# A change to a kernel

A Trainium2 kernel in raw Bass. Each change is traced through the code before it is run; then its result is given, and at the end why.

## The inputs

From the reference program:

~~~python
D_MODEL = 1024
BATCH = 1
SEQ = 256
DEPTH = 2
MEM_LEN = 256
HEAD_DIM = 64
N_SELF_HEADS = 12
N_KV_HEADS_SWA = 3
N_CROSS_HEADS = 4
SWA_WINDOW = 128
BLOCK = 128
ROPE_THETA = 10000.0
D_FF = 3584
N_EXPERTS = 8
TOP_K = 2
RMS_EPS = 1e-6
N_MIXERS = 2
MAX_START = 4096
SELF_W = N_SELF_HEADS * HEAD_DIM
KV_W_SWA = N_KV_HEADS_SWA * HEAD_DIM
CROSS_W = N_CROSS_HEADS * HEAD_DIM
IN_W_SWA = SELF_W + 2 * KV_W_SWA + CROSS_W
IN_W_SB = 3 * SELF_W + CROSS_W
MIX_W = SELF_W + CROSS_W
kernel_name = "hybrid_swa_stickbreak_memx_moe"
_drawn_inputs = setup_inputs
def setup_inputs(seed: int = 0) -> dict:
    key = jax.random.key(seed)
    ks = jax.random.split(key, 32)
    f32 = jnp.float32
    def nrm(k, shape, fan_in):
        return jax.random.normal(k, shape, f32) * (fan_in ** -0.5)
    def gain(k):
        return 1.0 + 0.05 * jax.random.normal(k, (D_MODEL,), f32)
    x = jax.random.normal(ks[0], (BATCH, SEQ, D_MODEL), f32)
    mem = jax.random.normal(ks[1], (BATCH, MEM_LEN, D_MODEL), f32)
    start = jax.random.randint(ks[2], (BATCH, 1), 0, MAX_START, dtype=jnp.int32)
    positions = start + jnp.arange(SEQ, dtype=jnp.int32)[None, :]
    return {
        "x": x,
        "mem": mem,
        "positions": positions,
        "l0_attn_pre_g": gain(ks[3]),
        "l0_mem_g": gain(ks[4]),
        "l0_w_in": nrm(ks[5], (D_MODEL, IN_W_SWA), D_MODEL),
        "l0_w_mem_kv": nrm(ks[6], (D_MODEL, 2 * CROSS_W), D_MODEL),
        "l0_sinks": 0.5 * jax.random.normal(ks[7], (N_SELF_HEADS,), f32),
        "l0_w_out": nrm(ks[8], (MIX_W, D_MODEL), MIX_W),
        "l0_attn_post_g": gain(ks[9]),
        "l0_ffn_pre_g": gain(ks[10]),
        "l0_w_gate": nrm(ks[11], (D_MODEL, D_FF), D_MODEL),
        "l0_w_up": nrm(ks[12], (D_MODEL, D_FF), D_MODEL),
        "l0_w_down": nrm(ks[13], (D_FF, D_MODEL), D_FF),
        "l0_ffn_post_g": gain(ks[14]),
        "l1_attn_pre_g": gain(ks[15]),
        "l1_mem_g": gain(ks[16]),
        "l1_w_in": nrm(ks[17], (D_MODEL, IN_W_SB), D_MODEL),
        "l1_w_mem_kv": nrm(ks[18], (D_MODEL, 2 * CROSS_W), D_MODEL),
        "l1_w_out": nrm(ks[19], (MIX_W, D_MODEL), MIX_W),
        "l1_attn_post_g": gain(ks[20]),
        "l1_ffn_pre_g": gain(ks[21]),
        "l1_w_router": nrm(ks[22], (D_MODEL, N_EXPERTS), D_MODEL),
        "l1_w_gate": nrm(ks[23], (N_EXPERTS, D_MODEL, D_FF), D_MODEL),
        "l1_w_up": nrm(ks[24], (N_EXPERTS, D_MODEL, D_FF), D_MODEL),
        "l1_w_down": nrm(ks[25], (N_EXPERTS, D_FF, D_MODEL), D_FF),
        "l1_ffn_post_g": gain(ks[26]),
    }
def setup_inputs(seed=0):
    import zlib
    import numpy as np
    out = dict(_drawn_inputs(seed))
    spreads = {}
    factors = {'l1_mem_g': 8.0}
    for name, (base, spread) in spreads.items():
        noise = np.random.default_rng([zlib.crc32(name.encode()), seed]).standard_normal(out[name].shape)
        drawn = base * np.exp(spread * noise) if base else spread * noise
        out[name] = __import__('jax').numpy.asarray(drawn.astype(out[name].dtype))
    for name, factor in factors.items():
        out[name] = (out[name] * factor).astype(out[name].dtype)
    return out
~~~

## The kernel

This version passes the check below. Parts that the changes do not touch are left out, as marked.

~~~python
from contextlib import ExitStack
import concourse.bass as bass
from concourse import mybir
P = 128
D = 1024
KD = D // P
S = 256
NT = S // P
HD = 64
NH = 12
NKV = 3
NC = 4
# ... lines 13 to 19 left out
CAP = 96
# ... lines 21 to 25 left out
EPS = 1e-6
# ... lines 27 to 55 left out
NORMS = ["l0_mem_g", "l0_attn_pre_g", "l0_attn_post_g", "l0_ffn_pre_g", "l1_mem_g", "l0_ffn_post_g",
         "l1_attn_pre_g", "l1_attn_post_g", "l1_ffn_pre_g", "l1_ffn_post_g"]
MEM0, PRE0, POST0, FPRE0, MEM1, FPOST0, PRE1, POST1, FPRE1, FPOST1 = range(len(NORMS))
NORM_ORDER = [(MEM0, 0), (MEM0, 1), (PRE0, 0), (PRE0, 1), (POST0, 0), (FPRE0, 0), (POST0, 1), (FPRE0, 1),
              (MEM1, 0), (MEM1, 1), (FPOST0, 0), (PRE1, 0), (FPOST0, 1), (PRE1, 1),
              (POST1, 0), (FPRE1, 0), (POST1, 1), (FPRE1, 1), (FPOST1, 0), (FPOST1, 1)]
NORM_COUNT = {x: n + 1 for n, x in enumerate(NORM_ORDER)}
NG = 2
PAIRS = (4, 5, 0, 1, 2, 3)
PAIR_COUNT = {p: n + 1 for n, p in enumerate(PAIRS)}
PAIR_BEFORE = {p: PAIRS[n - 2] for n, p in enumerate(PAIRS) if n >= 2}
MIX1 = (6, 4)
STORES = (((0, D),), ((0, D // 2), (D // 2, D)))
G = 32
NGRP = CAP // G
QUAD = P // G
FB_E = (1536, 2048)
FF_E = (0, 1536)
RING = 28672
class Banks:
# ... lines 76 to 78 left out
        self.at = {}
# ... lines 80 to 82 left out
        self.at[label] = (bank, n + 1)
        return self.drained[bank], n
    def full(self, label):
        bank, n = self.at[label]
        return self.filled[bank], n
    def empty(self, label):
        bank, n = self.at[label]
# ... lines 90 to 94 left out
def trunk(nc, t):
    with ExitStack() as ctx:
        def sb(name, shape, dt=F32):
            return ctx.enter_context(nc.sbuf_tensor(name, shape, dt))
        def sem(name):
            return ctx.enter_context(nc.semaphore(name))
        with ExitStack() as low:
            raw = low.enter_context(nc.sbuf_tensor("raw", [P, RAW, PW], F32))
            w_hi = low.enter_context(nc.sbuf_tensor("w_hi", [P, CUT, PW], F32R))
            w_lo = low.enter_context(nc.sbuf_tensor("w_lo", [P, CUT, PW], F32R))
            x_hi = low.enter_context(nc.sbuf_tensor("x_hi", [P, KD, S], F32R))
            x_lo = low.enter_context(nc.sbuf_tensor("x_lo", [P, KD, S], F32R))
        ring = sb("ring", [P, RING])
# ... lines 108 to 123 stand in the diff
        ones = sb("ones", [P, P])
        band_b = sb("band_b", [P, 2 * P], BF16)
        ident_b = sb("ident_b", [P, P], BF16)
# ... lines 127 to 129 left out
        before = work[:, P:2 * P]
# ... lines 131 to 137 left out
        sinks = sb("sinks", [P, NH])
        nsinks = sb("nsinks", [P, NH])
        mhalf = sb("mhalf", [P, 1])
# ... lines 141 to 146 stand in the diff
        esink = sb("esink", [P, NU, 4])
        recip = sb("recip", [P, NU, 4])
        wr = sb("wr", [P, KD, NE])
# ... lines 150 to 162 left out
        second = rank
# ... lines 164 to 179 left out
        psum = ctx.enter_context(nc.psum_tensor("psum", [P, 8, 512], F32))
# ... lines 181 to 184 left out
        probsT1 = xn[:, :, :].rearrange("p u (b h k q) -> p u b h k q", b=2, h=2, k=2)
        rope_q = xn[:, 0, :].rearrange("p (u c) -> p u c", u=2)
        rope_a = xn[:, 1, 0:512]
        rope_b = xn[:, 1, 512:1024]
        soft = memb[:, :, :].rearrange("p t d -> p (t d)")[:, 0:1536].rearrange("p (u b c) -> p u b c", u=2, b=2)
        stick = xn[:, :, :].rearrange("p t d -> p (t d)")[:, 0:1536].rearrange("p (u b c) -> p u b c", u=2, b=2)
# ... lines 191 to 195 left out
        qcT = mixT[:, 6:8, :]
        kdup = mixT[:, 0:3, :].rearrange("p k s -> p (k s)").rearrange("p (t g u c) -> p t g u c", t=NT, g=NKV, u=2)
        act0 = work[:, 0:1024].rearrange("p (t c) -> p t c", t=2)
        hid0 = work[:, 1024:3072].rearrange("p (u t c) -> p u t c", u=2, t=NT)
        act_e = memb[:, :, :].rearrange("p t d -> p (t d)")
# ... lines 201 to 203 left out
        picked_flat = reg_a[:, 1152:1152 + KD * CAP]
# ... lines 205 to 209 left out
        pick = work[:, 2560:2816].rearrange("p (t s) -> p t s", t=NT)
        x_rows = work[:, 3072:3072 + NGRP * D // QUAD]
        row_parts = [x[0:1, :, :].rearrange("p u c -> p (u c)") for x in (h_hi, h_lo)]
# ... lines 213 to 219 stand in the diff
        part0, part1 = xn, memb
        rows = mixT[:, :, :].rearrange("p (t a) s -> p t (a s)", t=NT)
        spare = reg_a[:, :].rearrange("p (t d) -> p t d", t=NT)
        xs = nc.dram_tensor("xs", (S, D), F32, kind="Internal").ap()
        xs_q = xs.rearrange("s (j m) -> (s j) m", j=QUAD)
        ys = nc.dram_tensor("ys", (SLOTS + P, D), F32, kind="Internal").ap()
# ... lines 226 to 234 left out
        def bank(b, lo=0, hi=512):
            return psum[:, b, lo:hi]
# ... lines 237 to 247 left out
        gain_in = [sem(f"gain{i}_in") for i in range(NG)]
        consts, ident_ok = sem("consts"), sem("ident_ok")
        summed, rstd_ok, scaled, added = sem("summed"), sem("rstd_ok"), sem("scaled"), sem("added")
        act_chain, dve_chain, pool_chain = sem("act_chain"), sem("dve_chain"), sem("pool_chain")
        angles, sines = sem("angles"), sem("sines")
        roped = sem("roped")
        max_ok, norm_ok = sem("max_ok"), sem("norm_ok")
# ... lines 255 to 260 stand in the diff
        stored = sem("stored")
        slots_ok = sem("slots_ok")
        rows_ok, gap_raw, scaled_rows = sem("rows_ok"), sem("gap_raw"), sem("scaled_rows")
        rows_out, blank_ok, entries_ok = sem("rows_out"), sem("blank_ok"), sem("entries_ok")
        moved, table_back, table_ok = sem("moved"), sem("table_back"), sem("table_ok")
        rows_in, index_ok = sem("rows_in"), sem("index_ok")
# ... lines 267 to 272 stand in the diff
        gate_out, up_out, turned_ok = sem("gate_out"), sem("up_out"), sem("turned_ok")
        y_out, y_low_ok, y_mid, y_rows = sem("y_out"), sem("y_low_ok"), sem("y_mid"), sem("y_rows")
        picked_ok, pickT_ok = sem("picked_ok"), sem("pickT_ok")
        bk = Banks(filled, drained)
        def cols(w, lo, hi):
            w = w.rearrange("(k p) n -> p k n", p=P)
            return [w[:, 4 * half:4 * half + 4, lo:hi] for half in range(2)]
# ... lines 280 to 286 left out
        place = {x: n for n, x in enumerate(pieces)}
# ... lines 288 to 293 left out
        for lo, hi in IN0:
            loads += cols(t["l0_w_in"], lo, hi)
        for lo in (0, 512):
# ... lines 297 to 312 left out
        class Piece:
# ... lines 314 to 317 left out
            def source(self, e):
                lo, hi = FF_E[self.blk], FF_E[self.blk] + FB_E[self.blk]
# ... lines 320 to 351 left out
        def cut0_parts(i):
            lo, hi = CUT0_COLS[i]
            return [x[:, CUT0_SLOT[i], lo:hi] for x in (w_hi, w_lo)]
        def cut0_raw(i):
            lo, hi = CUT0_COLS[i]
# ... lines 357 to 373 left out
        def _(pe):
# ... lines 375 to 394 left out
            def turn(norm, tag, banks, tiles=range(NT), src=xn):
                for tt in tiles:
                    pe.wait_ge(scaled, NORM_COUNT[norm, tt])
# ... lines 398 to 488 left out
            def scores(u, layer, i, tt, q, k, keys):
                lo, hi = keys
# ... lines 491 to 873 left out
            def keep_running(n):
                pe.wait_ge(drained[1], bk.count[1])
                for _ in range(n):
                    pe.matmul(bank(1), h_hi[:, 0, 0:P], h_hi[:, 1, :],
# ... lines 878 to 880 left out
            def router_rows(tt, b):
                for k in range(KD):
# ... lines 883 to 886 left out
                    ins = pe.matmul(bank(b, 0, 12 * NE).rearrange("p (n e) -> p n e", e=NE),
                                    xT[:, k, tt * P:(tt + 1) * P],
                                    wr[:, k, :].unsqueeze(1).to_broadcast((P, 12, NE)),
                                    start=(k == 0), stop=(k == KD - 1))
                end(ins, ("logits", tt))
            turn(FPRE1, "f1T", (2, 3), [0])
# ... lines 893 to 895 left out
            for hf in range(2):
                if hf == 0:
                    pe.wait_ge(half_ok, 1)
                else:
                    pe.wait_ge(scaled, NORM_COUNT[FPRE1, 1])
                label = ("f1T", 1, hf)
                begin(label, 6 + hf)
                for c in range(4):
                    k = 4 * hf + c
                    ins = pe.transpose(bank(6 + hf, c * P, (c + 1) * P), xn[:, 1, k * P:(k + 1) * P], ident[:, :])
# ... lines 906 to 912 left out
            pe.matmul(bank(5, NE, 2 * NE), ones_b[:, :], chosen_b[:, 0, :], start=True, stop=False)
            pe.matmul(bank(5, NE, 2 * NE), before_b[:, :], chosen_b[:, 1, :], start=False, stop=True)
            pe.matmul(bank(5, 2 * NE, 3 * NE), ones_b[:, :], chosen_b[:, 0, :], start=True, stop=False)
# ... lines 916 to 924 stand in the diff
                    for tt in range(NT):
                        ins = pe.matmul(bank(4 + hf, c * CAP, (c + 1) * CAP), rows[:, tt, k * P:(k + 1) * P],
                                        pick[:, tt, 0:CAP], start=(tt == 0), stop=(tt == NT - 1))
# ... lines 928 to 930 left out
            def expert_job(j, last, second_half=None):
# ... lines 932 to 935 left out
                def expert_cols(kind, blk, second_half=None):
                    w = FB_E[blk] // QUAD
                    b0 = 0 if kind == "g" else NGRP
                    for k in range(KD):
# ... lines 940 to 942 left out
                        for g in range(NGRP):
                            for c in range(QUAD):
                                ins = pe.matmul(psum[G * c:G * c + G, b0 + g, 0:w], picked[:, g, k, :],
# ... lines 946 to 948 left out
                def expert_down(blk):
# ... lines 950 to 952 left out
                    for i in range(n):
                        x = landed("d", blk, i).rearrange("p (c n) -> p c n", c=2)
                        first, final = blk == 0 and i == 0, blk == 1 and i == n - 1
                        for c in range(2):
                            for q, (hf, g) in enumerate(((0, 0), (0, 1), (0, 2), (1, 0))):
                                pe.matmul(psum[G * q:G * q + G, 6, :], h[:, g, 2 * i + c, :],
                                          x[:, c, hf * 512:(hf + 1) * 512], start=(first and c == 0),
                                          stop=(final and c == 1), skip_group_check=True)
                        for q, (g, c) in enumerate(((1, 0), (2, 0), (1, 1), (2, 1))):
                            ins = pe.matmul(psum[G * q:G * q + G, 7, :], h[:, g, 2 * i + c, :], x[:, c, 512:1024],
                                            start=first, stop=final, skip_group_check=True)
                        ins.then_inc(eaten, 1)
                def turn_last():
                    pe.wait_ge(pick_last_ok, 1)
                    pe.wait_ge(gate_out, 2 * j + 2)
                    for b in range(2):
                        for tt in range(NT):
                            ins = pe.transpose(bank(0, (NT * b + tt) * P, (NT * b + tt + 1) * P),
                                               pick_last[:, b, tt, :], ident[:, :])
# ... lines 972 to 984 left out
                expert_down(1)
                if not last:
                    return
# ... lines 988 to 1006 stand in the diff
            pe.wait_ge(tables_ok, 1)
            last_job = pe.value_load(job_i[0:1, MAX_OVER + 1:MAX_OVER + 2], min_val=NE - 1, max_val=MAX_JOBS - 1)
            with pe.Fori(NE - 2, last_job) as j:
# ... lines 1010 to 1012 left out
        def _(act):
            links = [0]
            def link(ins):
                links[0] += 1
                ins.then_inc(act_chain, 1)
                act.wait_ge(act_chain, links[0])
            def copy(label, out, src, scale=None):
                act.wait_ge(*bk.full(label))
                act.activation(out, src, ACT.Copy, scale=1.0 if scale is None else scale)\
                    .then_inc(bk.empty_sem(label), 1)
            def square_sum(norm, tt, out, src):
                act.activation(out, src, ACT.Square, accum_out=ssq[:, norm, tt:tt + 1]).then_inc(summed, 1)
# ... lines 1025 to 1029 left out
            def exps(u, i, layer, nk):
                K = nk * P
                if u >= 2 and u != UNITS1[0][0] and u != UNITS1[1][0]:
                    for b in range(2):
                        act.wait_ge(*bk.full(("pT", u - 2, b)))
# ... lines 1035 to 1037 left out
                for b in range(2):
                    for s2 in range(2):
                        h = 2 * s2 + b
                        ins = act.activation(probs[:, u % 2, b, s2, 0:K], bank(2 * (u % 2) + b, s2 * K, (s2 + 1) * K),
                                             ACT.Exp, scale=SCALE, bias=nmax[:, u, h:h + 1],
                                             accum_out=psum_e[:, u, h:h + 1])
# ... lines 1044 to 1069 left out
            def raise_part(label, out, src):
                act.wait_ge(*bk.full(label))
                act.activation(out, src, ACT.Copy).then_inc(part_hi, 1)
            def cut_high(m, n, round_no, free):
# ... lines 1074 to 1076 left out
                act.activation(w_hi[:, m % CUT, :], raw[:, n % RAW, :], ACT.Copy).then_inc(hi_ok, 1)
# ... lines 1078 to 1080 left out
            def cut_high_in(i):
# ... lines 1082 to 1085 left out
                act.activation(cut0_parts(i)[0], cut0_raw(i), ACT.Copy).then_inc(hi_ok, 1)
# ... lines 1087 to 1095 left out
            act.activation(ones_r, ones[0:1, :], ACT.Copy).then_inc(row_hi, 1)
            act.wait_ge(gain_row_in[PRE0], 16)
            act.activation(row_parts[0], gains[0:1, PRE0, :], ACT.Copy).then_inc(row_hi, 1)
# ... lines 1099 to 1102 left out
            for tt in range(NT):
                act.wait_ge(x_in[tt], 16)
                act.wait_ge(*bk.full(("mem0T", tt, 1)))
# ... lines 1106 to 1134 left out
            def post_norm(norm, tt, labels, out):
                for hf in range(2):
                    act.wait_ge(*bk.full(labels + (tt, hf)))
                at = bk.at[labels + (tt, 0)][0]
                square_sum(norm, tt, out[:, tt, :], psum[:, at:at + 2, :].rearrange("p a b -> p (a b)"))
# ... lines 1140 to 1149 left out
            for tt in range(NT):
                act.wait_ge(*bk.full(("f0T", tt, 1)))
                square_sum(MEM1, tt, xn[:, tt, :], memb[:, tt, :])
            for i, (kind, b, half) in enumerate(pieces):
                tt = half
                if kind == "g":
                    label = ("g0", b, tt)
                    act.wait_ge(*bk.full(label))
# ... lines 1158 to 1169 left out
            def cut_high1st(i):
# ... lines 1171 to 1173 left out
                act.activation(cut1_parts(i)[0], raw[:, n % RAW, cut1_cols(i)], ACT.Copy).then_inc(hi_ok, 1)
# ... lines 1175 to 1187 left out
            def log_terms(*pairs):
                for p in pairs:
                    for b in range(2):
                        act.wait_ge(*bk.full(("z", p, b)))
                    if p in PAIR_BEFORE:
                        act.wait_ge(*bk.full(("zc", PAIR_BEFORE[p], 1)))
# ... lines 1194 to 1199 left out
            def stick_exp(p):
                for b in range(2):
                    act.wait_ge(*bk.full(("zc", p, b)))
                if p in PAIR_BEFORE:
                    act.wait_ge(*bk.full(("os", PAIR_BEFORE[p])))
# ... lines 1205 to 1251 left out
            def drain_rows(tt):
                for hf in range(2):
                    label = ("f1T", tt, hf)
                    copy(label, xT[:, 4 * hf:4 * hf + 4, tt * P:(tt + 1) * P],
# ... lines 1256 to 1272 stand in the diff
            act.activation(gate2[:, :, 1:2], gate2[:, :, 0:1], ACT.Exp).then_inc(gexp_ok, 1)
            copy(("pre-gather", 0), picked.rearrange("p g k s -> p k g s")[:, 0:4],
                 bank(4, 0, 4 * CAP).rearrange("p (k g s) -> p k g s", k=4, g=NGRP))
            act.sem_inc(picked_ok, 1)
            act.sem_inc(y_out, 1)
            def expert_job(j, last):
                def gate(blk):
# ... lines 1280 to 1283 left out
                    act.activation(act_e[:, 0:NGRP * w].rearrange("p (g c) -> p g c", g=NGRP),
                                   psum[:, 0:NGRP, 0:w], ACT.Silu).then_inc(gate_out, 1)
                gate(0)
# ... lines 1287 to 1293 stand in the diff
                        act.activation(psum[:, 2 + 2 * tt:4 + 2 * tt, :].rearrange("p a b -> p (a b)"), part0[:, tt, :],
                                       ACT.Copy).then_inc(below_ok, 1)
                    act.wait_ge(gate_ok, 1)
                    act.wait_ge(eaten, NJP * j + NJP)
                    for b in range(2):
                        act.activation(h_hi[:, b, :], bank(6 + b), ACT.Copy, scale=gate_last[:, b:b + 1])\
                            .then_inc(y_hi_ok, 1)
# ... lines 1301 to 1304 left out
                act.activation(y_low[G:2 * G, :], psum[2 * G:3 * G, 7, :], ACT.Copy)
                act.activation(y_low[2 * G:3 * G, :], psum[3 * G:4 * G, 7, :], ACT.Copy)
                act.activation(y_sb[0:G, 512:1024], psum[3 * G:4 * G, 6, :], ACT.Copy).then_inc(y_low_ok, 1)
                act.activation(y_sb[0:CAP, 0:512], psum[0:CAP, 6, :], ACT.Copy,
                               scale=gate_of[0:CAP, bass.ds(j, 1)]).then_inc(y_out, 1)
# ... lines 1310 to 1312 left out
            last_job = act.value_load(job_i[0:1, MAX_OVER + 1:MAX_OVER + 2], min_val=NE - 1, max_val=MAX_JOBS - 1)
            with act.Fori(NE - 2, last_job) as j:
                expert_job(j, False)
# ... lines 1316 to 1323 stand in the diff
            def link(ins):
                links[0] += 1
                ins.then_inc(dve_chain, 1)
                dve.wait_ge(dve_chain, links[0])
            def copy(label, out, src, scale=None):
                dve.wait_ge(*bk.full(label))
                ins = dve.tensor_copy(out, src) if scale is None else \
                    dve.tensor_scalar(out, src, scale, None, ALU.mult)
                ins.then_inc(bk.empty_sem(label), 1)
            def inverse_rms(norm, tt):
                dve.wait_ge(rstd_ok, NORM_COUNT[norm, tt])
            def gain_here(norm, tt):
                if tt == 0:
                    dve.wait_ge(gain_in[norm % NG], 16 * (norm // NG))
            def scale_rows(norm, tt, out, src):
                gain_here(norm, tt)
                inverse_rms(norm, tt)
                ins = dve.scalar_tensor_tensor(out=out, in0=src, scalar=rstd[:, norm, tt:tt + 1],
                                               in1=gains[:, norm % NG, :], op0=ALU.mult, op1=ALU.mult)
                ins.then_inc(scaled, 1)
                dve.wait_ge(scaled, NORM_COUNT[norm, tt])
# ... lines 1345 to 1349 left out
            def add_normed(norm, tt, out, src):
                dve.tensor_tensor(out[:, tt, :], src, gains[:, norm % NG, :], ALU.mult).then_inc(scaled, 1)
                dve.wait_ge(scaled, NORM_COUNT[norm, tt])
                inverse_rms(norm, tt)
                dve.scalar_tensor_tensor(out=hres[:, tt, :], in0=out[:, tt, :], scalar=rstd[:, norm, tt:tt + 1],
                                         in1=hres[:, tt, :], op0=ALU.mult, op1=ALU.add).then_inc(added, 1)
            def post_norm(norm, tt, labels, out):
                at = bk.at[labels + (tt, 0)][0]
                gain_here(norm, tt)
                dve.wait_ge(summed, NORM_COUNT[norm, tt])
                add_normed(norm, tt, out, psum[:, at:at + 2, :].rearrange("p a b -> p (a b)"))
                for hf in range(2):
                    dve.sem_inc(bk.empty_sem(labels + (tt, hf)), 1)
            def pre_norm(norm, tt, src):
                scale_rows(norm, tt, xn[:, tt, :], src[:, tt, :])
            def row_max(u, layer, i, tt, nk):
                K = nk * P
                for b in range(2):
                    dve.wait_ge(*bk.full(("s", u, b)))
# ... lines 1369 to 1375 left out
                else:
                    dve.tensor_scalar(nmax[:, u, :], nmax[:, u, :], -SCALE, None, ALU.mult).then_inc(max_ok, 1)
# ... lines 1378 to 1413 left out
            def lower_turned(tag, tt):
                for hf in range(2):
                    label = (tag, tt, hf)
                    part = (slice(None), slice(4 * hf, 4 * hf + 4), slice(tt * P, (tt + 1) * P))
                    lower_part(label, x_lo[part], bank(bk.at[label][0]).rearrange("p (c s) -> p c s", c=4),
                               x_hi[part])
            def cut_rest_in(i):
                dve.wait_ge(hi_ok, i + 1)
                hi, lo = cut0_parts(i)
                dve.tensor_tensor(lo, cut0_raw(i), hi.bitcast(F32), ALU.subtract).then_inc(lo_ok, 1)
            def scale_first(norm, src):
                b = bk.at["gain", norm, 0][0]
                for hf in range(2):
                    dve.wait_ge(*bk.full(("gain", norm, hf)))
                for tt in range(NT):
                    inverse_rms(norm, tt)
                    dve.scalar_tensor_tensor(out=xn[:, tt, :], in0=src[:, tt, :], scalar=rstd[:, norm, tt:tt + 1],
                                             in1=psum[:, b:b + 2, :].rearrange("p a b -> p (a b)"), op0=ALU.mult,
                                             op1=ALU.mult).then_inc(scaled, 1)
                dve.wait_ge(scaled, NORM_COUNT[norm, NT - 1])
# ... lines 1434 to 1468 left out
            for n, (tag, tt) in enumerate(ROPE):
# ... lines 1470 to 1475 left out
                dve.wait_ge(*bk.full(label))
# ... lines 1477 to 1485 left out
                if tag == "b":
                    dve.wait_ge(*bk.full(("qT", "a", tt)))
# ... lines 1488 to 1514 left out
            for i, (kind, b, half) in enumerate(pieces):
# ... lines 1516 to 1521 left out
                if kind == "u":
                    label = ("u0", b, tt)
                    dve.wait_ge(*bk.empty(("g0", b, tt)))
                    dve.wait_ge(*bk.full(label))
                    dve.tensor_tensor(hid0[:, b % 2, tt, :].rearrange("p (c q) -> p q c", c=CB),
                                      act0[:, tt, :].rearrange("p (q c) -> p q c", c=CB),
                                      bank(bk.at[label][0]).rearrange("p (q c) -> p q c", c=CB),
                                      ALU.mult).then_inc(bk.empty_sem(label), 1)
# ... lines 1530 to 1532 left out
            def cut_rest1st(i):
                n = cut1_load(i)
                dve.wait_ge(hi_ok, BASE1 + i + 1)
                hi, lo = cut1_parts(i)
                dve.tensor_tensor(lo, raw[:, n % RAW, cut1_cols(i)], hi.bitcast(F32), ALU.subtract).then_inc(lo_ok, 1)
# ... lines 1538 to 1567 left out
            def mix_low(u, tt):
                part = [x[:, 1, :].rearrange("p (c s) -> p c s", c=2)[:, :, tt * P:(tt + 1) * P]
# ... lines 1570 to 1572 left out
            def stick_low(p):
                hi, lo = mix1(p, slice(0, S))
# ... lines 1575 to 1618 left out
            def gain_rows(norm, tt, n_added):
                gain_here(norm, tt)
                dve.wait_ge(added, n_added + tt + 1)
                dve.tensor_tensor(xn[:, tt, :], hres[:, tt, :], gains[:, norm % NG, :], ALU.mult).then_inc(scaled, 1)
                dve.wait_ge(scaled, NORM_COUNT[norm, tt])
# ... lines 1624 to 1636 stand in the diff
                                         in1=hres[:, 1, cs], op0=ALU.mult, op1=ALU.add)\
                    .then_inc(half_added if hf == 0 else added, 1)
            for hf, cs in enumerate(halves):
                dve.wait_ge(*((half_added, 1) if hf == 0 else (added, 6)))
                dve.tensor_tensor(xn[:, 1, cs], hres[:, 1, cs], gains[:, FPRE1 % NG, cs], ALU.mult)\
                    .then_inc(half_ok if hf == 0 else scaled, 1)
            dve.wait_ge(scaled, NORM_COUNT[FPRE1, 1])
            for tt in range(NT):
                dve.wait_ge(*bk.full(("logits", tt)))
# ... lines 1646 to 1650 left out
            link(dve.tensor_tensor(mask2[:, :, :, :],
                                   iota_s[:, 0:NE].unsqueeze(1).unsqueeze(1).to_broadcast((P, NT, 2, NE)),
                                   top_i[:, :, 0:2].unsqueeze(3).to_broadcast((P, NT, 2, NE)), ALU.is_equal))
            dve.tensor_tensor(chosen_b[:, :, :], mask2[:, :, 0, :], mask2[:, :, 1, :], ALU.add)\
                .then_inc(chosen_ok, 1)
            link(dve.tensor_tensor(chosen[:, :, :], mask2[:, :, 0, :], mask2[:, :, 1, :], ALU.add))
            dve.tensor_tensor(gate2[:, :, 0:1], top_v[:, :, 1:2], top_v[:, :, 0:1], ALU.subtract).then_inc(gap_raw, 1)
            inverse_rms(FPRE1, NT - 1)
            dve.wait_ge(gap_raw, 1)
            dve.tensor_tensor(gate2[:, :, 0:1], gate2[:, :, 0:1], rstd[:, FPRE1, :].unsqueeze(2), ALU.mult)\
                .then_inc(gap_ok, 1)
            dve.wait_ge(*bk.full(("rank",)))
            dve.tensor_copy(over[:, 0, :], bank(5, 2 * NE, 3 * NE))
            dve.scalar_tensor_tensor(out=rank[:, :, :], in0=bank(5, 0, NT * NE).rearrange("p (t e) -> p t e", t=NT),
                                     scalar=1.0, in1=chosen[:, :, :], op0=ALU.add, op1=ALU.mult)\
# ... lines 1666 to 1671 left out
            link(dve.tensor_scalar(slot_of[:, :, :], rank[:, :, :], -1.0, None, ALU.add))
            link(dve.tensor_scalar(over[:, 1, :], over[:, 0, :], float(CAP), None, ALU.is_gt))
            link(dve.scalar_tensor_tensor(out=over[:, 3, :], in0=over[:, 0, :], scalar=float(2 * CAP),
                                          in1=over[:, 1, :], op0=ALU.is_gt, op1=ALU.add))
            link(dve.tensor_tensor_scan(over[:, 2, :], ones[:, 0:NE], over[:, 3, :], 0.0, ALU.mult, ALU.add))
# ... lines 1677 to 1692 left out
            for tt in range(NT):
                for c in range(2):
                    ins = dve.scalar_tensor_tensor(out=junk8[:, 0:NE], in0=slot_of[:, tt, :], scalar=1.0,
                                                   in1=mask2[:, tt, c, :], op0=ALU.mult, op1=ALU.mult,
                                                   accum_out=row_f[:, tt, c:c + 1])
                    link(ins)
            dve.tensor_copy(row_i[:, :, :], row_f[:, :, :]).then_inc(entries_ok, 1)
            def expert_job(j, last):
                def hidden(blk):
# ... lines 1702 to 1707 left out
                    dve.tensor_tensor(x.rearrange("p (g c r) -> p g c r", g=NGRP, r=G),
                                      act_e[:, 0:NGRP * w].rearrange("p (g r c) -> p g c r", g=NGRP, r=G),
                                      psum[:, NGRP:2 * NGRP, 0:w].rearrange("p g (r c) -> p g c r", r=G),
                                      ALU.mult).then_inc(up_out, 1)
# ... lines 1712 to 1720 left out
                if last:
                    gate = gate_of[:, bass.ds(j, 1)]
                    dve.tensor_copy(gate_last[0:CAP, 0:1], gate[0:CAP])
                    dve.tensor_copy(gate_last[CAP:P, 0:1], gate[0:G])
# ... lines 1725 to 1729 left out
                    for b in range(2):
                        dve.wait_ge(y_hi_ok, b + 1)
                        dve.scalar_tensor_tensor(out=h_lo[:, b, :], in0=bank(6 + b), scalar=gate_last[:, b:b + 1],
                                                 in1=h_hi[:, b, :].bitcast(F32), op0=ALU.mult, op1=ALU.subtract)\
                            .then_inc(y_lo_ok, 1)
                    return
                dve.wait_ge(y_low_ok, j + 1)
                for g in (1, 2):
                    ins = dve.tensor_tensor(y_sb[G * g:G * g + G, 512:1024], psum[G * (g - 1):G * g, 7, :],
                                            y_low[G * g:G * g + G, :], ALU.add)
                ins.then_inc(y_mid, 1)
                dve.wait_ge(y_mid, j + 2)
                dve.tensor_scalar(y_sb[0:CAP, 512:1024], y_sb[0:CAP, 512:1024], gate_of[0:CAP, bass.ds(j, 1)], None,
                                  ALU.mult).then_inc(y_rows, 1)
            for j in range(NE - 2):
                expert_job(j, False)
            dve.wait_ge(tables_ok, 1)
            last_job = dve.value_load(job_i[0:1, MAX_OVER + 1:MAX_OVER + 2], min_val=NE - 1, max_val=MAX_JOBS - 1)
            with dve.Fori(NE - 2, last_job) as j:
# ... lines 1749 to 1764 stand in the diff
            def link(ins):
                links[0] += 1
                ins.then_inc(pool_chain, 1)
                pool.wait_ge(pool_chain, links[0])
            def load_gain(n):
                g = t[NORMS[n]].rearrange("(a d) -> a d", a=1).to_broadcast((P, D))
                pool.dma_start(gains[:, n % NG, :], g).then_inc(gain_in[n % NG], 16)
            def where(m, lo, cmp, fill, step, ch):
                x = m[:, lo:lo + P]
                return pool.affine_select(out=x, in_=x, compare_op=cmp, fill=fill, base=0, pattern=[[step, P]],
# ... lines 1775 to 1783 stand in the diff
            where(ident, 0, ALU.not_equal, 1.0, -1, 1).then_inc(ident_ok, 1)
            for tt in range(NT):
                inverse_rms(MEM0, tt)
# ... lines 1787 to 1796 left out
            link(pool.tensor_copy(blank[:, :, 1:2], goal_of[:, :].unsqueeze(2)))
            link(pool.iota(row_i[:, :, :], pattern=[[P, NT], [0, 2]], base=0, channel_multiplier=1))
            link(pool.tensor_copy(entry[:, :, :, 0:1], row_i[:, :, :].unsqueeze(3)))
            link(pool.iota(row_i[:, :, :], pattern=[[P, NT], [S, 2]], base=0, channel_multiplier=1))
            link(pool.tensor_copy(entry[:, :, :, 1:2], row_i[:, :, :].unsqueeze(3)))
            pool.dma_start(table.rearrange("(j p) f -> p j f", p=P), blank[:, :, :]).then_inc(blank_ok, 16)
            for tt in range(NT):
                inverse_rms(PRE0, tt)
# ... lines 1805 to 1810 left out
            pool.tensor_copy(ident_b[:, :], ident[:, :])
# ... lines 1812 to 1814 left out
            def expert_rows():
                pool.wait_ge(tables_ok, 1)
                pool.tensor_scalar(expert_at[:, :], iota_s[:, 0:NE], float(P), None, ALU.mult)
                link(pool.tensor_tensor(moved_by[:, :], over[:, 2, :], over[:, 3, :], ALU.subtract))
                for tt in range(NT):
                    pool.tensor_scalar(second[:, tt, :], slot_of[:, tt, :], float(CAP), None, ALU.is_ge)
                    pool.tensor_scalar(third[:, tt, :], slot_of[:, tt, :], float(2 * CAP), float(P - CAP),
                                       ALU.is_ge, ALU.mult)
                link(pool.tensor_scalar(moved_by[:, :], moved_by[:, :], float(P), float(NE * P - CAP),
                                        ALU.mult, ALU.add))
                link(pool.tensor_tensor(moved_by[:, :], moved_by[:, :], expert_at[:, :], ALU.subtract))
                for tt in range(NT):
                    pool.tensor_tensor(second[:, tt, :], second[:, tt, :], moved_by[:, :], ALU.mult)
                    ins = pool.tensor_tensor(slot_of[:, tt, :], slot_of[:, tt, :], expert_at[:, :], ALU.add)
                link(ins)
                link(pool.tensor_tensor(second[:, :, :], second[:, :, :], third[:, :, :], ALU.add))
                pool.tensor_tensor(slot_of[:, :, :], slot_of[:, :, :], second[:, :, :], ALU.add).then_inc(slots_ok, 1)
# ... lines 1832 to 1835 left out
                        pool.indirect_dma_start(
                            out=table, out_offset=bass.IndirectOffsetOnAxis(ap=row_i[:, tt, c:c + 1], axis=0),
                            in_=entry[:, tt, c, :], in_offset=None).then_inc(moved, 16)
# ... lines 1839 to 1844 stand in the diff
                            ins = pool.tensor_scalar(x[:, b, tt, lo:hi], iota_s[:, first:first + hi - lo],
                                                     row_f[:, tt, c:c + 1], None, ALU.is_equal)
                link(ins)
                pool.tensor_tensor(pick_last[:, :, :, :], pick_last[:, :, :, :], pick_at[:, :, :, :], ALU.add)\
# ... lines 1849 to 1859 left out
                link(pool.tensor_copy(token_f.unsqueeze(2), table_q[:, :, 0:1]))
                link(pool.tensor_scalar(token_f, token_f, float(QUAD), None, ALU.mult))
                link(pool.tensor_scalar(token_f, token_f, quad, None, ALU.add))
                pool.tensor_copy(goal_of[:, :].unsqueeze(2), table_in[:, :, 1:2])
                link(pool.tensor_copy(gate_of[:, :].unsqueeze(2), table_in[:, :, 2:3].bitcast(F32)))
# ... lines 1865 to 1869 left out
                with pool.Fori(0, n_jobs - 1) as j:
# ... lines 1871 to 1873 left out
                    pool.tensor_tensor(idle[:, 0:1], mhalf[:, :], mhalf[:, :], ALU.add)
                    for g in range(NGRP):
                        pool.indirect_dma_start(
                            out=x_rows[:, g * D // QUAD:(g + 1) * D // QUAD], out_offset=None, in_=xs_q,
# ... lines 1878 to 1884 left out
                    pool.tensor_tensor(idle[:, 1:2], mhalf[:, :], mhalf[:, :], ALU.add)
                    pool.indirect_dma_start(
                        out=ys, out_offset=bass.IndirectOffsetOnAxis(ap=give_i[0:CAP, 0:1], axis=0),
                        in_=y_sb[0:CAP, :], in_offset=None).then_inc(moved, 16)
# ... lines 1889 to 1892 left out
            for norm, tt in NORM_ORDER:
                if norm not in (MEM0, PRE0):
                    inverse_rms(norm, tt)
                if (norm, tt) == (PRE0, NT - 1):
                    pool.wait_ge(roped, len(ROPE))
                    for u in range(NT):
                        pool.wait_ge(*bk.full(("qT", "b", u)))
                    pool.memset(zeros, 0.0).then_inc(zeros_ok, 1)
                    load_gain(MEM0 + NG)
                if tt == NT - 1 and norm + NG < len(NORMS) and norm not in (MEM0, POST1):
                    pool.wait_ge(scaled, NORM_COUNT[norm, tt])
                    load_gain(norm + NG)
                if (norm, tt) == (FPRE1, NT - 1):
                    for u in range(NT):
                        pool.wait_ge(scaled_rows, u + 1)
                        pool.dma_start(xs[u * P:(u + 1) * P, :], xn[:, u, :]).then_inc(rows_out, 16)
# ... lines 1909 to 1911 left out
        def _(sp):
            for tt in range(NT):
                sp.dma_start(memb[:, tt, :], t["mem"][0, tt * P:(tt + 1) * P, :]).then_inc(mem_in[tt], 16)
# ... lines 1915 to 1970 left out
            for tt in range(NT):
                for lo, hi in STORES[tt]:
                    n_stored += 1
                    sp.wait_ge(added, 6 + n_stored)
                    sp.dma_start(t["out"][0, tt * P:(tt + 1) * P, lo:hi], hres[:, tt, lo:hi]).then_inc(stored, 16)
# ... lines 1976 to 1994 left out
~~~

## The check

Each version is built for the chip and then run in the instruction-level simulator with its race detector on. The run must end, and the outputs must be finite and agree with the reference within bounds. A version can fail by a data race, a semaphore race, a deadlock, NaN or inf, wrong values, a read of memory that it has not written, or a refusal by the build. The simulator fills memory that was never written with NaN and refuses most reads of bytes that still belong to an earlier tile.

## Change 1, to the kernel above

~~~diff
--- before.py
+++ after.py
@@ -108,16 +108,19 @@
         h_hi = sb("h_hi", [P, 2, FB], F32R)
         h_lo = sb("h_lo", [P, 2, FB], F32R)
         hres = sb("hres", [P, NT, D])
-        memb = sb("memb", [P, NT, D])
+        with ExitStack() as low:
+            memb = low.enter_context(nc.sbuf_tensor("memb", [P, NT, D], F32))
+        memb_r = sb("memb_r", [P, NT, D], F32R)
         xn = sb("xn", [P, NT, D])
         reg_a = sb("reg_a", [P, 2 * D])
         reg_b = sb("reg_b", [P, 2 * D])
-        mixT = sb("mixT", [P, KD, S])
+        with ExitStack() as low:
+            mixT = low.enter_context(nc.sbuf_tensor("mixT", [P, KD, S], F32))
+        mixT_r = sb("mixT_r", [P, KD, S], F32R)
         gains = sb("gains", [P, NG, D])
         with ExitStack() as low:
             work = low.enter_context(nc.sbuf_tensor("work", [P, 5632], F32))
-        sb("work_below", [P, 5120])
-        late = sb("late", [P, 512], F32R)
+        sb("work_below", [P, 5632])
         ident = sb("ident", [P, P])
         upper_neg = sb("upper_neg", [P, P])
         ones_neg = sb("ones_neg", [P, P])
@@ -141,6 +144,7 @@
         halfpi = sb("halfpi", [P, 1])
         ssq = sb("ssq", [P, len(NORMS), NT])
         rstd = sb("rstd", [P, len(NORMS), NT])
+        ssq2 = sb("ssq2", [P, 3, 2])
         NU = 2 * (NKV + 1) * NT
         nmax = sb("nmax", [P, NU, 4])
         psum_e = sb("psum_e", [P, NU, 4])
@@ -213,7 +217,7 @@
         ones_r = x_lo[0:1, 0, 0:P]
         pick_last = work[:, 2560:3072].rearrange("p (b t s) -> p b t s", b=2, t=NT)
         pick_at = work[:, 2048:2560].rearrange("p (b t s) -> p b t s", b=2, t=NT)
-        pickT = late[:, :].rearrange("p (b t s) -> p b t s", b=2, t=NT)
+        pickT = mixT_r[:, 0:3, :].rearrange("p n (t s) -> p n t s", t=NT)
         LAST_SLOTS = ((0, 0, CAP, 0), (0, CAP, P, 0), (1, 0, 2 * G, G), (1, 2 * G, P, G))
         zeros = xn[:, 0, :]
         y_sb = work[:, 4096:5120]
@@ -255,6 +259,7 @@
         soft_a, soft_b, stick_a, stick_b = sem("soft_a"), sem("soft_b"), sem("stick_a"), sem("stick_b")
         silu_ok = sem("silu_ok")
         half_added, half_ok = sem("half_added"), sem("half_ok")
+        half_squared, half_gained = sem("half_squared"), sem("half_gained")
         gap_ok, gexp_ok, chosen_ok, tables_ok = sem("gap_ok"), sem("gexp_ok"), sem("chosen_ok"), sem("tables_ok")
         pick_ok = sem("pick_ok")
         silu1_ok = sem("silu1_ok")
@@ -267,6 +272,7 @@
         zeros_ok, cleared, pick_last_ok = sem("zeros_ok"), sem("cleared"), sem("pick_last_ok")
         parts_in = [sem(f"parts{tt}_in") for tt in range(NT)]
         whole_in = [sem(f"whole{tt}_in") for tt in range(NT)]
+        end_squared, end_gained = sem("end_squared"), sem("end_gained")
         below_ok, y_hi_ok, y_lo_ok, gate_ok = sem("below_ok"), sem("y_hi_ok"), sem("y_lo_ok"), sem("gate_ok")
         back_full = sem("back_full")
         eaten, x_full = sem("eaten"), sem("x_full")
@@ -916,9 +922,9 @@
             ins = pe.matmul(bank(5, 2 * NE, 3 * NE), ones_b[:, :], chosen_b[:, 1, :], start=False, stop=True)
             end(ins, ("rank",))
             keep_running(3)
-            pe.wait_ge(rows_ok, NT)
             pe.wait_ge(pick_ok, 1)
             for hf in range(2):
+                pe.wait_ge(rows_ok, 2 * NT - 1 + hf)
                 begin(("pre-gather", hf), 4 + hf)
                 for c in range(4):
                     k = 4 * hf + c
@@ -988,19 +994,23 @@
                 pe.wait_ge(pickT_ok, 1)
                 pe.matmul(bank(1), ident[:, :], hid_e[:, 0:512], start=True, stop=True, skip_group_check=True)
                 pe.wait_ge(below_ok, NT)
-                def own(b, hf, part, lo, hi, tt):
-                    return pe.matmul(bank(2 + 2 * tt + hf), pickT[lo:hi, b, tt, :], part[lo:hi, b, :],
+                def own(n, part, tt):
+                    b, hf = ((0, 0), (0, 1), (1, 1))[n]
+                    return pe.matmul(bank(2 + 2 * tt + hf), pickT[:, n, tt, :], part[:, b, :],
                                      start=False, stop=False, skip_group_check=True)
-                for n, (ok, part) in enumerate(((y_hi_ok, h_hi), (y_lo_ok, h_lo))):
-                    pe.wait_ge(ok, 1)
-                    for tt in range(NT):
-                        own(0, 0, part, 0, CAP, tt)
-                        own(0, 1, part, CAP, P, tt)
-                    pe.wait_ge(ok, 2)
-                    for tt in range(NT):
-                        ins = own(1, 1, part, 0, P, tt)
-                        if n == 1:
-                            ins.then_inc(back_full, 1)
+                pe.wait_ge(y_hi_ok, 1)
+                for tt in range(NT):
+                    own(0, h_hi, tt)
+                    own(1, h_hi, tt)
+                pe.wait_ge(y_hi_ok, 2)
+                for tt in range(NT):
+                    own(2, h_hi, tt)
+                for tt in range(NT):
+                    pe.wait_ge(y_lo_ok, 1)
+                    own(0, h_lo, tt)
+                    own(1, h_lo, tt)
+                    pe.wait_ge(y_lo_ok, 2)
+                    own(2, h_lo, tt).then_inc(back_full, 1)
             expert_job(0, False, bk.empty(("pre-gather", 1)))
             for j in range(1, NE - 2):
                 expert_job(j, False)
@@ -1256,17 +1266,29 @@
                          bank(bk.at[label][0]).rearrange("p (c s) -> p c s", c=4))
             post_norm(POST1, 0, ("mix", 1), spare)
             pre_norm(FPRE1, 0, 4)
-            post_norm(POST1, 1, ("mix", 1), spare)
+            def lay_out_rows(tt, hf):
+                act.wait_ge(rstd_ok, NORM_COUNT[FPRE1, tt])
+                cs = slice(hf * KD // 2, (hf + 1) * KD // 2)
+                act.activation(rows[:, tt, :].rearrange("p (c m) -> p c m", c=KD)[:, cs, :],
+                               xn[:, tt, :].rearrange("p (m c) -> p c m", c=KD)[:, cs, :], ACT.Copy,
+                               scale=rstd[:, FPRE1, tt:tt + 1]).then_inc(rows_ok, 1)
+            at = bk.at["mix", 1, 1, 0][0]
+            for hf in range(2):
+                act.wait_ge(*bk.full(("mix", 1, 1, hf)))
+            act.activation(spare[:, 1, 0:512], psum[:, at, :], ACT.Square, scale=D ** -0.5,
+                           accum_out=ssq2[:, 2, 0:1]).then_inc(half_squared, 1)
+            act.wait_ge(half_gained, 1)
+            act.activation(spare[:, 1, 512:1024], psum[:, at + 1, :], ACT.Square, scale=D ** -0.5,
+                           accum_out=ssq2[:, 2, 1:2]).then_inc(summed, 1)
             drain_rows(0)
+            lay_out_rows(0, 0)
             pre_norm(FPRE1, 1, 4)
             drain_rows(1)
-            for tt in range(NT):
-                act.wait_ge(rstd_ok, NORM_COUNT[FPRE1, tt])
-                act.activation(rows[:, tt, :].rearrange("p (c m) -> p c m", c=KD),
-                               xn[:, tt, :].rearrange("p (m c) -> p c m", c=KD), ACT.Copy,
-                               scale=rstd[:, FPRE1, tt:tt + 1]).then_inc(rows_ok, 1)
-            for tt in range(NT):
-                act.wait_ge(rows_ok, tt + 1)
+            lay_out_rows(0, 1)
+            lay_out_rows(1, 0)
+            lay_out_rows(1, 1)
+            for tt in range(NT):
+                act.wait_ge(rows_ok, 2 * NT)
                 act.activation(xn[:, tt, :], xn[:, tt, :], ACT.Copy, scale=rstd[:, FPRE1, tt:tt + 1])\
                     .then_inc(scaled_rows, 1)
             act.wait_ge(gap_ok, 1)
@@ -1287,7 +1309,10 @@
                 gate(1)
                 if last:
                     act.wait_ge(x_full, 1)
-                    act.activation(late[:, :], bank(0), ACT.Copy).then_inc(pickT_ok, 1)
+                    act.activation(pickT[0:CAP, 0], bank(0, 0, S)[0:CAP].rearrange("p (t s) -> p t s", t=NT), ACT.Copy)
+                    act.activation(pickT[CAP:P, 1], bank(0, 0, S)[CAP:P].rearrange("p (t s) -> p t s", t=NT), ACT.Copy)
+                    act.activation(pickT[:, 2], bank(0, S, 2 * S).rearrange("p (t s) -> p t s", t=NT), ACT.Copy)\
+                        .then_inc(pickT_ok, 1)
                     act.wait_ge(up_out, 2 * j + 2)
                     for tt in range(NT):
                         act.wait_ge(whole_in[tt], 16)
@@ -1316,8 +1341,11 @@
             expert_job(last_job, True)
             for tt in range(NT):
                 act.wait_ge(back_full, tt + 1)
-                square_sum(FPOST1, tt, spare[:, tt, :],
-                           psum[:, 2 + 2 * tt:4 + 2 * tt, :].rearrange("p a b -> p (a b)"))
+                for hf in range(2):
+                    if hf == 1:
+                        act.wait_ge(end_gained, 2 * tt + 1)
+                    act.activation(spare[:, tt, hf * 512:(hf + 1) * 512], bank(2 + 2 * tt + hf), ACT.Square,
+                                   scale=D ** -0.5, accum_out=ssq2[:, tt, hf:hf + 1]).then_inc(end_squared, 1)
         @block.vector
         def _(dve):
             links = [0]
@@ -1624,13 +1652,19 @@
             post_norm(POST1, 0, ("mix", 1), xn)
             gain_rows(FPRE1, 0, 4)
             at = bk.at["mix", 1, 1, 0][0]
+            for hf in range(2):
+                dve.wait_ge(*bk.full(("mix", 1, 1, hf)))
+            dve.tensor_tensor(xn[:, 1, 512:1024], psum[:, at + 1, :], gains[:, POST1 % NG, 512:1024], ALU.mult)\
+                .then_inc(half_gained, 1)
+            dve.wait_ge(half_squared, 1)
+            dve.tensor_tensor(xn[:, 1, 0:512], psum[:, at, :], gains[:, POST1 % NG, 0:512], ALU.mult)\
+                .then_inc(scaled, 1)
             dve.wait_ge(summed, NORM_COUNT[POST1, 1])
-            dve.tensor_tensor(xn[:, 1, :], psum[:, at:at + 2, :].rearrange("p a b -> p (a b)"),
-                              gains[:, POST1 % NG, :], ALU.mult).then_inc(scaled, 1)
+            inverse_rms(POST1, 1)
+            dve.wait_ge(half_gained, 1)
             dve.wait_ge(scaled, NORM_COUNT[POST1, 1])
             for hf in range(2):
                 dve.sem_inc(bk.empty_sem(("mix", 1, 1, hf)), 1)
-            inverse_rms(POST1, 1)
             halves = [slice(hf * D // 2, (hf + 1) * D // 2) for hf in range(2)]
             for hf, cs in enumerate(halves):
                 dve.scalar_tensor_tensor(out=hres[:, 1, cs], in0=xn[:, 1, cs], scalar=rstd[:, POST1, 1:2],
@@ -1749,16 +1783,27 @@
                 expert_job(j, False)
             expert_job(last_job, True)
             gain_here(FPOST1, 0)
-            for tt in range(NT):
-                dve.wait_ge(summed, NORM_COUNT[FPOST1, tt])
-                dve.tensor_tensor(part1[:, tt, :], psum[:, 2 + 2 * tt:4 + 2 * tt, :].rearrange("p a b -> p (a b)"),
-                                  gains[:, FPOST1 % NG, :], ALU.mult).then_inc(scaled, 1)
-                dve.wait_ge(scaled, NORM_COUNT[FPOST1, tt])
+            def end_gain(tt, hf):
+                if hf == 1:
+                    dve.wait_ge(back_full, tt + 1)
+                else:
+                    dve.wait_ge(end_squared, 2 * tt + 1)
+                cs = slice(hf * 512, (hf + 1) * 512)
+                dve.tensor_tensor(part1[:, tt, cs], bank(2 + 2 * tt + hf), gains[:, FPOST1 % NG, cs], ALU.mult)\
+                    .then_inc(end_gained, 1)
+            def end_rows(tt):
                 inverse_rms(FPOST1, tt)
+                dve.wait_ge(end_gained, 2 * tt + 2)
                 for lo, hi in STORES[tt]:
                     dve.scalar_tensor_tensor(out=hres[:, tt, lo:hi], in0=part1[:, tt, lo:hi],
                                              scalar=rstd[:, FPOST1, tt:tt + 1], in1=hres[:, tt, lo:hi],
                                              op0=ALU.mult, op1=ALU.add).then_inc(added, 1)
+            end_gain(0, 1)
+            end_gain(0, 0)
+            end_rows(0)
+            end_gain(1, 1)
+            end_gain(1, 0)
+            end_rows(1)
         @block.gpsimd
         def _(pool):
             links = [0]
@@ -1775,9 +1820,20 @@
                                           channel_multiplier=ch)
             def inverse_rms(norm, tt):
                 x = rstd[:, norm, tt:tt + 1]
+                if (norm, tt) in BY_HALVES:
+                    n, (ok, first), second = BY_HALVES[norm, tt]
+                    pool.wait_ge(ok, first)
+                    link(pool.tensor_scalar(ssq2[:, n, 0:1], ssq2[:, n, 0:1], EPS, None, ALU.add))
+                    pool.wait_ge(*second)
+                    link(pool.tensor_tensor(x, ssq2[:, n, 1:2], ssq2[:, n, 0:1], ALU.add))
+                    pool.tensor_tensor(x, x, mhalf[:, 0:1], ALU.pow).then_inc(rstd_ok, 1)
+                    return
                 pool.wait_ge(summed, NORM_COUNT[norm, tt])
                 link(pool.tensor_scalar(x, ssq[:, norm, tt:tt + 1], 1.0 / D, EPS, ALU.mult, ALU.add))
                 pool.tensor_tensor(x, x, mhalf[:, 0:1], ALU.pow).then_inc(rstd_ok, 1)
+            BY_HALVES = {(POST1, 1): (2, (half_squared, 1), (summed, NORM_COUNT[POST1, 1])),
+                         (FPOST1, 0): (0, (end_squared, 1), (end_squared, 2)),
+                         (FPOST1, 1): (1, (end_squared, 3), (end_squared, 4))}
             pool.memset(ones[:, :], 1.0).then_inc(ones_ok, 1)
             pool.memset(mhalf[:, :], -0.5)
             link(pool.memset(ident[:, :], 0.0))
@@ -1839,6 +1895,7 @@
                 link(pool.tensor_scalar(last_f[:, :], job_f[:, MAX_OVER:MAX_OVER + 1], -1.0, -float(P), ALU.add, ALU.mult))
                 link(pool.tensor_scalar(row_f[:, :, :], row_f[:, :, :], last_f[:, 0:1], None, ALU.add))
                 pool.wait_ge(*bk.full(("pre-gather", 1)))
+                pool.memset(mixT[:, 0:2, :], 0.0)
                 for tt in range(NT):
                     for c, x in enumerate((pick_last, pick_at)):
                         for b, lo, hi, first in LAST_SLOTS:
~~~

### Trace

1. The hunks in order.
 - `memb` and `mixT` are opened in a closed `ExitStack`, followed by `memb_r` and `mixT_r` (F32R). `late` goes and `work_below` grows to 5632.
 - `ssq2` [P, 3, 2] is new. `pickT` becomes `mixT_r[:, 0:3, :]`.
 - There are four new semaphores.
 - PE: `rows_ok` waits are split, and `own` takes full-height operands with a new order.
 - ACT: `lay_out_rows` works by halves. The POST1 tile 1 square, the `pickT` copies and the FPOST1 squares are also split.
 - DVE: POST1 tile 1 and FPOST1 gains are split.
 - Pool: `BY_HALVES`, and a memset of `mixT[:, 0:2, :]`.

2. Allocation. `memb` takes 2*1024*4 = 8192 bytes and so does `memb_r`. `mixT` takes 8*256*4 = 8192 and so does `mixT_r`. This is the same shape of alias as `work`/`work_below`, whose 22528 bytes are now covered by one 5632-word tensor instead of 5120 + 512 words. Net growth is `ssq2`, 24 bytes a partition. The total cannot be formed from the printed lines. `memb_r` has no printed user.

3. Layout of `pickT`. `turn_last` writes bank 0 at `(NT * b + tt) * P`, so b=0 is columns 0..255 and b=1 is 256..511. ACT copies columns 0..255 of partitions 0..95 into n=0, the same columns of partitions 96..127 into n=1, and 256..511 into n=2. Start partitions are 0, 96 and 0. `own` maps n to (b, hf) = (0,0), (0,1), (1,1), the three old products.

4. Who writes the rest of n=0 (partitions 96..127) and n=1 (0..95)? `pool.memset(mixT[:, 0:2, :], 0.0)` covers chunks 0 and 1 whole. Zero is also exact as F32R. The other factor, `h_hi[:, 0, :]` and `h_lo[:, 0, :]`, comes from all 128 partitions of bank 6. `expert_down` writes those through q = 0..3 and `gate_last` fills both partition ranges, so zero times finite adds nothing.

5. Does the memset hit live rows? `rows` tile 0 is `mixT[:, 0:4]`, read by the pre-gather matmuls. The memset stands after `pool.wait_ge(*bk.full(("pre-gather", 1)))`, and the Trainium skill's TensorE page has matmuls completing in program order, so hf=0 is finished too. Toward ACT: the memset precedes the `link(ins)` of the selections and then `pick_last_ok`, which PE awaits before the transposes; ACT awaits `x_full`. The Pool link waits on a later instruction's completion across all cores. Each Q7 takes its instructions in order, so the memset is behind that count. Whether an omitted view also keeps data in `mixT[:, 0:3]` during the jobs is not shown.

6. Row layout. ACT increments `rows_ok` in the order (0,0)=1, (0,1)=2, (1,0)=3, (1,1)=4. PE awaits 2*NT-1+hf, that is 3 then 4. hf=0 reads chunks k=0..3 of both tiles, written by increments 1 and 3. hf=1 reads chunks 4..7, increments 2 and 4. `KD // 2` slices give 0:4 and 4:8.

7. `lay_out_rows(0, 0)` now overwrites `mixT[:, 0:2]` earlier. Could mix matmuls of layer 1 still read it? ACT has just awaited `bk.full` of ("mix", 1, 1, 0) and (…, 1), the last mix groups, so any such reads would be behind. Its source `xn[:, 0]` is final before the f1T transposes that `drain_rows(0)` awaits. The in-place scaling of `xn` follows `rows_ok` 4.

8. POST1 tile 1. ACT squares bank `at` (`half_squared`=1), awaits `half_gained` 1, then squares `at+1` and increments `summed` once. DVE reads `at+1` first, increments `half_gained`, awaits `half_squared`, then reads `at`. At every moment the two are in different banks. DVE's first step needs only the full banks, so there is no cycle. The banks are released after DVE has seen `summed`, `half_gained` and `scaled`.

9. DVE now writes `xn[:, 1, 512:1024]` before `summed`. Who else holds it? `stick` covers flat 0..1535, which ends at column 511 of tile 1. `probsT1` feeds matmuls ahead of mix, behind the full wait. `zeros` is tile 0. The lower half waits on `half_squared`, after ACT's earlier work. Nothing printed collides.

10. Would the moved `inverse_rms(POST1, 1)` on DVE stall? Pool awaits `half_squared` 1, adds EPS, awaits `summed`, adds the halves, applies pow and increments `rstd_ok`. None of these needs the bank release or `added` 6. With `scale=D ** -0.5`, Square sums to the mean, so mean + EPS to the power -0.5 stands. `BY_HALVES` is bound before the first call of `inverse_rms`, and its local `second` does not touch the tensor of that name in `expert_rows`.

11. Final products. PE does both h_hi groups, then per tile three products of h_lo. `back_full` becomes 1 after tile 0's last and 2 after tile 1's last. `y_lo_ok` is awaited at 1 and 2 before use; repeated waits are satisfied. Banks 2..5 are still accumulated with `start=False` over ACT's data. The blk=1 outputs are 2048//4 = 512 wide in banks 0..5 across four 32-partition outputs, so the bits in those banks are set, as the Trainium skill's PSUM page requires.

12. End phase by hand. Tile 0: ACT awaits `back_full` 1 and reads bank 2 (`end_squared` 1). DVE awaits `back_full` 1 and reads bank 3 (`end_gained` 1). ACT awaits 1, reads bank 3 (2). DVE awaits `end_squared` 1, reads bank 2 (2). Meanwhile PE writes only banks 4 and 5. Tile 1: ACT bank 4 (3), DVE bank 5 (3), ACT awaits 2*1+1 = 3 and reads bank 5 (4), DVE awaits 3 and reads bank 4 (4). Pool awaits 1, 2, 3, 4 on `end_squared`. All agree.

13. `part1` is `memb`, also `act_e`. Is the earlier write by DVE ordered? `up_out` 2j+2 is awaited by ACT before `below_ok`, which PE awaits before `back_full`. Loading of the parts precedes `whole_in`, on the same path. `end_rows` awaits `end_gained` 2*tt+2 before reading. FPOST1 no longer raises `summed` or `scaled`. Those were the last counts, and no printed wait names them. `added` still counts one for tile 0 and two for tile 1, as `sp` expects.

14. Weighing. No fault follows from the printed lines. The riskiest new access is the reuse of `mixT` for `pickT`, with zeros written by Pool; it is closed by the pre-gather wait in front and by `pick_last_ok` and `x_full` behind. What remains is an unseen user of `mixT` or an unseen wait on a changed count. The forecast is that the run ends with correct values.

Verdict before the run: it passes the check (chance of passing: 85 in 100).

### Result

The version read memory that it had not written, or went out of bounds.

~~~text
RuntimeError: Attempt to read data for sbuf tensor mixT_r (id: 21) accessed memory that's potentially conflicting with
  - mixT (line 118, 
~~~

## Trying a fix

The message, cut after "line 118,", says that a read through `mixT_r` (id 21) met bytes that still belong to `mixT`, the tensor below it. Both share one address. `pickT` is a view of `mixT_r`, and `own` reads all 128 partitions of it. ACT writes chunk 0 only in partitions 0..95, chunk 1 only in 96..127, chunk 2 whole. The remainder was last written by `pool.memset(mixT[:, 0:2, :], 0.0)`, through the other tensor, so the first product finds foreign bytes in 96..127. That memset line sets it off: right values, wrong owner. A repair has to write those zeros through `mixT_r`. ACT can do so beside its copies, as F32R: the finite transposes in bank 0 times 0.0. No other printed line reads `mixT_r` or `memb_r`.

~~~diff
--- before.py
+++ after.py
@@ -1312,4 +1312,8 @@
                     act.activation(pickT[0:CAP, 0], bank(0, 0, S)[0:CAP].rearrange("p (t s) -> p t s", t=NT), ACT.Copy)
                     act.activation(pickT[CAP:P, 1], bank(0, 0, S)[CAP:P].rearrange("p (t s) -> p t s", t=NT), ACT.Copy)
+                    act.activation(pickT[CAP:P, 0], bank(0, 0, S)[CAP:P].rearrange("p (t s) -> p t s", t=NT), ACT.Copy,
+                                   scale=0.0)
+                    act.activation(pickT[0:CAP, 1], bank(0, 0, S)[0:CAP].rearrange("p (t s) -> p t s", t=NT), ACT.Copy,
+                                   scale=0.0)
                     act.activation(pickT[:, 2], bank(0, S, 2 * S).rearrange("p (t s) -> p t s", t=NT), ACT.Copy)\
                         .then_inc(pickT_ok, 1)
@@ -1896,5 +1900,4 @@
                 link(pool.tensor_scalar(row_f[:, :, :], row_f[:, :, :], last_f[:, 0:1], None, ALU.add))
                 pool.wait_ge(*bk.full(("pre-gather", 1)))
-                pool.memset(mixT[:, 0:2, :], 0.0)
                 for tt in range(NT):
                     for c, x in enumerate((pick_last, pick_at)):
~~~

All three chunks of `pickT` are now written whole through `mixT_r`, by one engine, before `pickT_ok`, so no byte that `own` reads belongs to `mixT`. Bank 0 holds 0 or 1 in every partition, so scale 0.0 gives exact zeros. No count, wait or space total changes; the removed memset signalled nothing. The remaining risk is a fault in the end phase that this stop hid, or an unseen user of `mixT`. Passing is the likelier outcome. Chance of passing: 84 in 100.

The patched version passed the check.

The passing run confirms that the refusal went away once `pickT` was filled whole through `mixT_r`, and that the end phase hid no second fault; the patched version was not run on a chip. The patch only quiets the simulator's ownership check, since the products read the same zeros as before; it adds no wait. The memset did not set the refusal off by itself, and removing it alone would not have helped: `lay_out_rows` had already written those bytes under `mixT`. Nor did a repair have to write zeros: `own` with its former partition ranges would read only what ACT writes. It gives up zeroing on Pool ahead of the last job: ACT makes two more copies before `pickT_ok`. No other printed place needs mending.

## Why change 1 failed

The rule comes from the check's own text: most reads of bytes that still belong to an earlier tensor are refused, whatever values they hold and however well the write is ordered. Before the change `late` was an alias too, but ACT filled it whole under the name that PE read.

On a chip the old bytes would be the same zeros. The memset precedes the linked Pool selections and `pick_last_ok`, which PE awaits long before `own`. By the printed code only the checker objects; this was not run on a chip.

The trace in hindsight. Step 4 went wrong. It asks who writes the rest of slots 0 and 1, answers with the memset that "covers chunks 0 and 1 whole", and goes on to the arithmetic of zero. It took a write under `mixT` to serve a read under `mixT_r`, although step 2 had already recorded that the two names overlap. Setting the partitions that ACT writes beside those that `own` reads would have shown the gap.

Step 2's comparison with `work`/`work_below` lent false comfort: `sb("work_below", [P, 5632])` binds no name, so nothing reads through it. Step 14 picked the right access but closed it by semaphores alone, which order the memset and leave its ownership untouched, so its sentence that no fault follows from the printed lines is false. The counts in steps 6, 8, 11 and 12 hold on recount.

To carry over. When a buffer moves onto an alias of another tensor in raw Bass, compare the partitions and columns written through the alias with those read through it. For most reads a fill under the old name does not count for this simulator, even when it is correctly ordered.
